# A change to a kernel

A Trainium2 kernel in Tile for eight cores. Each change is traced through the code before it is run; then its result is given, and at the end why.

## The reference

~~~python
import jax, jax.numpy as jnp
from jax import lax
import numpy as np
D_MODEL = 1024
BATCH = 1
SEQ = 2048
DEPTH = 1
MEM_LEN = 256
N_MIXERS = 2
CHUNK = 64
NORM_EPS = 1e-6
GLA_HEADS = 4
GLA_DK = (D_MODEL // 2) // GLA_HEADS
GLA_DV = D_MODEL // GLA_HEADS
GLA_GATE_RANK = 16
GLA_TAU = 16.0
HGRN_EXPAND = 128
HGRN_HEADS = D_MODEL // HGRN_EXPAND
HGRN_DF = HGRN_EXPAND
HGRN_FDIM = HGRN_HEADS * HGRN_DF
HGRN_DI = D_MODEL // HGRN_HEADS
XA_HEADS = 4
XA_DH = 128
XA_DIM = XA_HEADS * XA_DH
MLP_HIDDEN = 4 * D_MODEL
MIX_OUT_DIM = D_MODEL + XA_DIM
GLA_SPLITS = (GLA_HEADS * GLA_DK, GLA_HEADS * GLA_DK, GLA_HEADS * GLA_DV, GLA_GATE_RANK, D_MODEL, XA_DIM)
HGRN_SPLITS = (HGRN_FDIM, HGRN_FDIM, D_MODEL, D_MODEL, XA_DIM)
GLA_IN_DIM = sum(GLA_SPLITS)
HGRN_IN_DIM = sum(HGRN_SPLITS)
kernel_name = "hybrid_gla_hgrn2_memxattn_sqrelu"
def rms_norm(x, gain):
    x32 = x.astype(jnp.float32)
    y = x32 * lax.rsqrt(jnp.mean(x32 * x32, axis=-1, keepdims=True) + NORM_EPS)
    return (y * gain.astype(jnp.float32)).astype(x.dtype)
def split_cols(a, sizes):
    idx = [int(v) for v in np.cumsum(sizes)[:-1]]
    return jnp.split(a, idx, axis=-1)
def chunked_gated_linear_attention(q, k, v, log_decay):
    B, T, H, dk = q.shape
    dv = v.shape[-1]
    n = T // CHUNK
    def to_chunks(a):
        return a.astype(jnp.float32).reshape(B, n, CHUNK, H, a.shape[-1]).transpose(1, 0, 3, 2, 4)
    causal = jnp.tril(jnp.ones((CHUNK, CHUNK), dtype=bool))[None, None, :, :, None]
    def step(S, inp):
        qb, kb, vb, gb = inp
        b = jnp.cumsum(gb, axis=2)
        rel = jnp.exp(jnp.where(causal, b[:, :, :, None, :] - b[:, :, None, :, :], -jnp.inf))
        attn = jnp.einsum('bhtd,bhsd,bhtsd->bhts', qb, kb, rel)
        o = (jnp.einsum('bhtd,bhdv->bhtv', qb * jnp.exp(b), S)
             + jnp.einsum('bhts,bhsv->bhtv', attn, vb))
        b_last = b[:, :, -1, :]
        S = (jnp.exp(b_last)[..., None] * S
             + jnp.einsum('bhsd,bhsv->bhdv', kb * jnp.exp(b_last[:, :, None, :] - b), vb))
        return S, o
    S0 = jnp.zeros((B, H, dk, dv), jnp.float32)
    _, o = lax.scan(step, S0, (to_chunks(q), to_chunks(k), to_chunks(v), to_chunks(log_decay)))
    return o.transpose(1, 0, 3, 2, 4).reshape(B, T, H, dv)
def gla_branch(h, w_in, w_gate2, b_gate, out_gain):
    B, T, _ = h.shape
    q, k, v, g_lr, r, xq = split_cols(h @ w_in, GLA_SPLITS)
    q = q.reshape(B, T, GLA_HEADS, GLA_DK) * (GLA_DK ** -0.5)
    k = k.reshape(B, T, GLA_HEADS, GLA_DK)
    v = v.reshape(B, T, GLA_HEADS, GLA_DV)
    z = (g_lr @ w_gate2 + b_gate).astype(jnp.float32)
    log_alpha = (jax.nn.log_sigmoid(z) / GLA_TAU).reshape(B, T, GLA_HEADS, GLA_DK)
    o = chunked_gated_linear_attention(q, k, v, log_alpha)
    o = rms_norm(o, out_gain) * jax.nn.silu(r.astype(jnp.float32)).reshape(B, T, GLA_HEADS, GLA_DV)
    return o.reshape(B, T, D_MODEL).astype(h.dtype), xq
def hgrn2_branch(h, w_in, lower_bound, out_gain):
    B, T, _ = h.shape
    q, f, i, g, xq = split_cols(h @ w_in, HGRN_SPLITS)
    q = jax.nn.silu(q).reshape(B, T, HGRN_HEADS, HGRN_DF) * (HGRN_DF ** -0.5)
    lb = lower_bound.astype(jnp.float32)
    forget = lb + (1.0 - lb) * jax.nn.sigmoid(f.astype(jnp.float32))
    k = (1.0 - forget).reshape(B, T, HGRN_HEADS, HGRN_DF)
    log_f = jnp.log(forget).reshape(B, T, HGRN_HEADS, HGRN_DF)
    i = i.reshape(B, T, HGRN_HEADS, HGRN_DI)
    o = chunked_gated_linear_attention(q, k, i, log_f)
    o = rms_norm(o, out_gain) * jax.nn.silu(g.astype(jnp.float32)).reshape(B, T, HGRN_HEADS, HGRN_DI)
    return o.reshape(B, T, D_MODEL).astype(h.dtype), xq
def memory_cross_attention(xq, m, w_kv):
    B, T, _ = xq.shape
    km, vm = split_cols(m @ w_kv, (XA_DIM, XA_DIM))
    qh = xq.reshape(B, T, XA_HEADS, XA_DH)
    km = km.reshape(B, -1, XA_HEADS, XA_DH)
    vm = vm.reshape(B, -1, XA_HEADS, XA_DH)
    scores = jnp.einsum('bthd,bmhd->bhtm', qh, km).astype(jnp.float32) * (XA_DH ** -0.5)
    p = jax.nn.softmax(scores, axis=-1).astype(vm.dtype)
    out = jnp.einsum('bhtm,bmhd->bthd', p, vm)
    return out.reshape(B, T, XA_DIM)
def sq_relu_mlp(h, w_up, w_down):
    u = jax.nn.relu(h @ w_up)
    return (u * u) @ w_down
def setup_float32(seed: int = 0) -> dict:
    key = jax.random.key(0)
    ks = jax.random.split(key, 20)
    n_gla = len(range(0, DEPTH, N_MIXERS))
    n_hgrn = len(range(1, DEPTH, N_MIXERS))
    f32 = jnp.float32
    def w(k, shape, fan_in):
        return jax.random.normal(k, shape, f32) * (fan_in ** -0.5)
    def gain(k, shape):
        return 1.0 + 0.02 * jax.random.normal(k, shape, f32)
    return {
        "x": jax.random.normal(ks[0], (BATCH, SEQ, D_MODEL), f32),
        "mem": jax.random.normal(ks[1], (BATCH, MEM_LEN, D_MODEL), f32),
        "norm_mix": gain(ks[2], (DEPTH, D_MODEL)),
        "norm_mem": gain(ks[3], (DEPTH, D_MODEL)),
        "w_kv": w(ks[4], (DEPTH, D_MODEL, 2 * XA_DIM), D_MODEL),
        "w_out": w(ks[5], (DEPTH, MIX_OUT_DIM, D_MODEL), MIX_OUT_DIM),
        "norm_mlp": gain(ks[6], (DEPTH, D_MODEL)),
        "w_up": w(ks[7], (DEPTH, D_MODEL, MLP_HIDDEN), D_MODEL),
        "w_down": w(ks[8], (DEPTH, MLP_HIDDEN, D_MODEL), MLP_HIDDEN),
        "gla_w_in": w(ks[9], (n_gla, D_MODEL, GLA_IN_DIM), D_MODEL),
        "gla_w_gate2": w(ks[10], (n_gla, GLA_GATE_RANK, GLA_HEADS * GLA_DK), GLA_GATE_RANK),
        "gla_b_gate": 0.1 * jax.random.normal(ks[11], (n_gla, GLA_HEADS * GLA_DK), f32),
        "gla_out_gain": gain(ks[12], (n_gla, GLA_DV)),
        "hgrn_w_in": w(ks[13], (n_hgrn, D_MODEL, HGRN_IN_DIM), D_MODEL),
        "hgrn_lower_bounds": 0.1 * jax.random.normal(ks[14], (DEPTH, HGRN_FDIM), f32),
        "hgrn_out_gain": gain(ks[15], (n_hgrn, HGRN_DI)),
        "final_norm": gain(ks[16], (D_MODEL,)),
    }
def reference_float32(x, mem, norm_mix, norm_mem, w_kv, w_out, norm_mlp, w_up, w_down,
              gla_w_in, gla_w_gate2, gla_b_gate, gla_out_gain,
              hgrn_w_in, hgrn_lower_bounds, hgrn_out_gain, final_norm):
    p = jax.nn.softmax(hgrn_lower_bounds.astype(jnp.float32), axis=0)
    lower_bounds = jnp.cumsum(p, axis=0) - p[0]
    for i in range(DEPTH):
        j = i // N_MIXERS
        h = rms_norm(x, norm_mix[i])
        m = rms_norm(mem, norm_mem[i])
        if i % N_MIXERS == 0:
            y_mix, xq = gla_branch(h, gla_w_in[j], gla_w_gate2[j], gla_b_gate[j], gla_out_gain[j])
        else:
            y_mix, xq = hgrn2_branch(h, hgrn_w_in[j], lower_bounds[i], hgrn_out_gain[j])
        y_mem = memory_cross_attention(xq, m, w_kv[i])
        x = x + jnp.concatenate([y_mix, y_mem.astype(y_mix.dtype)], axis=-1) @ w_out[i]
        x = x + sq_relu_mlp(rms_norm(x, norm_mlp[i]), w_up[i], w_down[i])
    return rms_norm(x, final_norm)
_drawn_inputs = setup_float32
def setup_float32(seed=0):
    import zlib
    import numpy as np
    out = dict(_drawn_inputs(seed))
    spreads = {}
    factors = {'norm_mix': 2.81,
     'norm_mem': 8.0,
     'norm_mlp': 9.997,
     'gla_out_gain': 18.874,
     'final_norm': 8.103}
    for name, (base, spread) in spreads.items():
        noise = np.random.default_rng([zlib.crc32(name.encode()), seed]).standard_normal(out[name].shape)
        drawn = base * np.exp(spread * noise) if base else spread * noise
        out[name] = __import__('jax').numpy.asarray(drawn.astype(out[name].dtype))
    for name, factor in factors.items():
        out[name] = (out[name] * factor).astype(out[name].dtype)
    return out
def setup_inputs():
    return {k: jnp.asarray(v).astype(jnp.bfloat16) for k, v in setup_float32(0).items()}
def reference(**inputs):
    out = reference_float32(**{k: v.astype(jnp.float32) for k, v in inputs.items()})
    return jax.tree.map(lambda v: v.astype(jnp.bfloat16), out)
~~~

## The kernel

This version passes the check below. Parts that the changes do not touch are left out, as marked.

~~~python
from contextlib import ExitStack
import numpy as np
import concourse.bass as bass
import concourse.tile as tile
from concourse import mybir
from concourse.libnrt import PhysicalAddress
from concourse.replica_groups import get_dma_mask_from_physical, logical_to_physical_core_id
BF = mybir.dt.bfloat16
F32 = mybir.dt.float32
ALU = mybir.AluOpType
ACTF = mybir.ActivationFunctionType
AX = mybir.AxisListType
ENG = mybir.EngineType
P = 128
D = 1024
KT = D // P
TOK = 256
NT = TOK // P
H = 4
DV = 256
EPS = 1e-6
ITAU = 1.0 / 16.0
QS = float(P) ** -0.5
LIM = 1100.0
GROUPS = [list(range(8))]
EIGHT = ("core_a", "core_b", "hbm")
def input_shard_spec():
    return {
        "x": (None, EIGHT, None),
        "mem": (None, EIGHT, None),
        "w_kv": (None, None, EIGHT),
    }
def kernel(tc: tile.TileContext, ins: dict, outs: list) -> None:
    nc = tc.nc
    V, S, G, T = nc.vector, nc.scalar, nc.gpsimd, nc.tensor
# ... lines 36 to 44 left out
    with ExitStack() as es:
# ... lines 46 to 54 left out
        def b2(shape, dt=BF):
            return tr.tile(shape, dt, name="b2")
        def f4(shape, dt):
            return gl.tile(shape, dt, name="f4", bufs=4)
        def bank(dt=F32):
            return ps.tile([P, 512 if dt == F32 else 1024], dt, name="bank")
        loads = []
        gates = []
        flag = cst.tile([1, 2], F32, name="flag")
        def load(dst, src, ahead=2):
            i = nc.sync.dma_start(out=dst, in_=src)
            while gates:
                tc.add_manual_dep(
# ... lines 68 to 71 left out
            if len(loads) >= ahead:
                tc.add_manual_dep(
# ... lines 74 to 79 left out
        xn = cst.tile([P, NT, D], BF, name="xn")
        xv = ins["x"][0].rearrange("(t p) d -> p t d", p=P)
        for c in range(2):
            nc.sync.dma_start(out=xn[:, :, c * 512 : c * 512 + 512], in_=xv[:, :, c * 512 : c * 512 + 512])
        rows = cst.tile([32, P], BF, name="rows")
        S.dma_start(out=rows[0:8, :], in_=ins["norm_mix"][0].rearrange("(k p) -> k p", p=P))
        S.preload_act_table_set("natural_log_exp_and_others")
        wg2 = cst.tile([P, 512], BF, name="wg2")
        w_g = cst.tile([P, KT, 32], BF, name="w_g")
        zero = cst.tile([P, P], BF, name="zero")
# ... lines 90 to 93 left out
        def win(c0):
            w = wp.tile([P, KT, 512], BF, name="w")
            load(w[:], w_in[:, :, c0 : c0 + 512])
            return w
        w_k = wp.tile([P, KT, 512], BF, name="w")
        for c in range(4):
            load(w_k[:, 2 * c : 2 * c + 2, :], w_in[:, 2 * c : 2 * c + 2, 512:1024], 4)
            if c == 1:
                memn = gl.tile([32, D], BF, name="memn")
                load(memn[:], ins["mem"][0], 4)
            if c == 2:
                with nc.allow_non_contiguous_dma("narrow gate projection"):
                    load(w_g[:, :, 0:16], w_in[:, :, 2048:2064], 4)
        w_v = [wp.tile([P, KT, 512], BF, name="w") for _ in range(2)]
# ... lines 108 to 111 left out
        wkv = gl.tile([P, KT, P], BF, name="wkv")
# ... lines 113 to 115 left out
        def wrow(src, c):
            w = wp.tile([P, 4, D], BF, name="w")
            load(w[:], src[:, 4 * c : 4 * c + 4, :])
            return w
        def gate_next(on):
            gates.append(on)
        ones = cst.tile([P, TOK], F32, name="ones")
        V.memset(ones[:], 1.0)
        epst = cst.tile([P, 1], F32, name="epst")
        V.memset(epst[:], EPS)
        onesb = cst.tile([P, P], BF, name="onesb")
        V.memset(onesb[:], 1.0)
        glr = cst.tile([P, TOK], BF, name="glr")
        onet = cst.tile([P, 1], F32, name="onet")
        V.memset(onet[:], 1.0)
        mhalf = cst.tile([P, H], F32, name="mhalf")
        V.memset(mhalf[:], -0.5)
        eyes = cst.tile([P, 2 * P], BF, name="eyes")
        ident, mask = eyes[:, 0:P], eyes[:, P : 2 * P]
        G.memset(eyes[:], 1.0)
        G.affine_select(ident, ident, [[1, P]], ALU.is_equal, 0.0, base=0, channel_multiplier=-1)
        brow = cst.tile([P, 2], F32, name="brow")
        G.tensor_copy(brow[:, 0:1], ident[:, 16:17])
        G.tensor_scalar(brow[:, 1:2], brow[:, 0:1], -1.0, 1.0, ALU.mult, ALU.add)
        G.affine_select(mask, mask, [[1, P]], ALU.is_ge, 0.0, base=0, channel_multiplier=-1)
        for q in range(4):
            G.dma_start(out=wg2[q * 32 : q * 32 + 16, :], in_=ins["gla_w_gate2"][0])
        at = gl.tile([P, H * NT, P], BF, name="at")
        G.memset(at[64:128, :, 0:64], 0.0)
        sout = gl.tile([P, 8, P], BF, name="sout")
        G.memset(sout[:, 0, :], 0.0)
        sst = gl.tile([P, 8, 132], BF, name="sst")
        G.memset(sst[:, :, 128:132], 0.0)
        def warm(n):
            pw = bank()
            for _ in range(n):
                T.matmul(pw[:, 0:P], zero[:], zero[:], start=True, stop=True)
        warm(22)
        def rstd_act(ms, nm, bias=None):
            ln = sm.tile(list(ms.shape), F32, name="ln_" + nm)
            S.activation(ln[:], ms, ACTF.Ln, bias=(bias or epst)[:])
            r = sm.tile(list(ms.shape), F32, name="rs_" + nm)
            S.activation(r[:], ln[:], ACTF.Exp, scale=-0.5)
            return r
        def transpose8(dst, src):
            for k in range(KT):
                T.transpose(dst[:, k * P : (k + 1) * P], src[:, k * P : (k + 1) * P], ident)
        def gained(dst, pt, gain, k0):
            V.tensor_tensor(
                dst, pt[:, 0 : 4 * P].rearrange("p (k t) -> p k t", k=4),
                gain[:, k0 : k0 + 4].unsqueeze(2).to_broadcast([P, 4, P]), ALU.mult,
            )
        hT = gl.tile([P, KT, TOK], BF, name="hT")
        msx = cst.tile([P, NT], F32, name="msx")
        ptx = [bank(BF) for _ in range(4)]
        def x_transpose(i):
            for t in range(NT):
                for k in range(2):
                    T.transpose(
                        ptx[i][:, (t * 2 + k) * P : (t * 2 + k + 1) * P],
                        xn[:, t, (2 * i + k) * P : (2 * i + k + 1) * P], ident,
                    )
        def x_gained(i):
            V.tensor_tensor(
                hT[:, 2 * i : 2 * i + 2, :].rearrange("p k (t f) -> p t k f", t=NT),
                ptx[i][:, 0:512].rearrange("p (t k f) -> p t k f", t=NT, k=2),
                g_mix[:, 2 * i : 2 * i + 2].unsqueeze(1).unsqueeze(3).to_broadcast([P, NT, 2, P]), ALU.mult,
            )
        rows2 = cst.tile([32, P], BF, name="rows2")
# ... lines 185 to 189 left out
        grow = cst.tile([P, DV], BF, name="grow")
        isv = cst.tile([P, 2], F32, name="isv")
        pid = G.partition_id()
        G.dma_start(out=isv[:], in_=half_d[bass.ds(pid * P, P), :])
        msp = cst.tile([P, 2, NT], F32, name="msp")
        def x_square(c, t):
            junk = b2([P, D])
            S.activation(
                junk[:, 0:512], xn[:, t, c * 512 : c * 512 + 512], ACTF.Square, scale=1.0 / 32.0,
                accum_out=msp[:, c, t : t + 1],
            )
        ptr = bank(BF)
        T.transpose(ptr[:, 0:8], rows[0:8, :], ident[0:8, 0:8])
        g_mix = cst.tile([P, 8], F32, name="g_mix")
# ... lines 204 to 213 left out
        def k_quarter(kq):
            for c in range(H):
                for k in (2 * kq, 2 * kq + 1):
                    T.matmul(
                        pks[c][:, 0:TOK], w_k[:, k, c * P : (c + 1) * P], hT[:, k, :],
                        start=k == 0, stop=k == KT - 1,
                    )
# ... lines 221 to 224 left out
        ln = sm.tile([P, NT], F32, name="ln_x")
        S.activation(ln[:], msx[:], ACTF.Ln, bias=epst[:])
        rsx = cst.tile([P, NT], F32, name="rsx")
        S.activation(rsx[:], ln[:], ACTF.Exp, scale=-0.5)
        msm = cst.tile([32, 1], F32, name="msm")
        junk = b2([P, D])
        S.activation(junk[0:32, :], memn[:], ACTF.Square, scale=1.0 / 32.0, accum_out=msm[:])
        lnm = sm.tile([32, 1], F32, name="ln_m")
        S.activation(lnm[:], msm[:], ACTF.Ln, bias=epst[0:32, :])
        rsm = sm.tile([32, 1], F32, name="rs_m")
        S.activation(rsm[:], lnm[:], ACTF.Exp, scale=-0.5)
        rhb = sm.tile([P, NT], BF, name="rhb")
        rlo = sm.tile([P, NT], F32, name="rlo")
# ... lines 238 to 244 left out
        hrs = cst.tile([P, NT], F32, name="hrs")
        G.tensor_scalar(hrs[:], rsx[:], 0.5, None, ALU.mult)
        ihr2 = cst.tile([P, NT], F32, name="ihr2")
        G.tensor_scalar(ihr2[:], msx[:], EPS, 4.0, ALU.add, ALU.mult)
        fold = {}
        for w, dt in ((64, BF), (32, BF), (32, F32)):
            m = cst.tile([P, P], dt, name="fold%d%s" % (w, "f" if dt == F32 else "b"))
# ... lines 252 to 269 left out
        rsG = cst.tile([P, TOK], F32, name="rsG")
        S.activation(rsG[:], pr[:, 0:TOK], ACTF.Identity, scale=brow[:, 1:2], bias=brow[:, 0:1])
        rsB = cst.tile([P, TOK], F32, name="rsB")
# ... lines 273 to 275 left out
        V.tensor_scalar(mn[0:32, :], memn[:], rsm[:], None, ALU.mult)
        def proj_T(w, dst, c2, scale, between=None, out=True):
            pb = bank()
            for c in range(2):
# ... lines 280 to 285 left out
                if c == 0 and between is not None:
                    between()
            o = dst[:, c2 * 2 : c2 * 2 + 2, :]
            pv = pb[:].rearrange("p (c t) -> p c t", c=2)
            rb = rsB[:].unsqueeze(1).to_broadcast([P, 2, TOK])
            def put(c=None):
                sl = slice(0, 2) if c is None else slice(c, c + 1)
                V.scalar_tensor_tensor(o[:, sl], pv[:, sl], scale, rb[:, sl], ALU.mult, ALU.mult)
            if not out:
                return put
            put()
        kT = gl.tile([P, H, TOK], BF, name="kT")
        absz = f4([P, H, TOK], F32)
        bc = gl.tile([P, H, TOK], F32, name="bc")
# ... lines 300 to 320 left out
        gcol = cst.tile([P, 18], F32, name="gcol")
# ... lines 322 to 326 left out
        mTs = gl.tile([P, KT, 32], BF, name="mTs")
# ... lines 328 to 331 left out
        mT = f4([P, 8, 256], BF)
        with tc.collective(replica_groups=GROUPS, shared_outs=[mT[:]], sems=1) as cc:
            cc.remote_dma_broadcast_einops(
                mT[:], mTs[:].rearrange("p k t -> p (k t)"), remote_sem=cc.sems[0],
                repeat="R p f -> S p R f",
            )
            cc.wait_inc(cc.sems[0], 16, acquire=[mT[:]])
        bes = cst.tile([P, H], F32, name="bes")
        kh = b2([P, H, TOK])
# ... lines 341 to 354 left out
        def kh_mult(h2, e):
            sl = slice(h2 * 2, h2 * 2 + 2)
            V.tensor_tensor(kh[:, sl, :], kT[:, sl, :], e[:], ALU.mult)
        vt = gl.tile([P, NT, D], BF, name="vt")
        def v_out(n, t, pb, eng):
            o = vt[:, t, n * 512 : (n + 1) * 512]
            if eng is S:
                S.activation(o, pb[:], ACTF.Identity, scale=rsx[:, t : t + 1])
            else:
                for c in range(2):
                    V.tensor_scalar(
                        o[:, c * DV : (c + 1) * DV], pb[:, c * DV : (c + 1) * DV],
                        rsx[:, t : t + 1], None, ALU.mult,
                    )
        def v_mm(n, t, pb, ks):
            for k in ks:
                T.matmul(
                    pb[:], hT[:, k, t * P : (t + 1) * P], w_v[n][:, k, :],
                    start=k == 0, stop=k == KT - 1,
                )
# ... lines 375 to 382 left out
        khn = gl.tile([P, H * NT, P], BF, name="khn")
        def kh_transpose(h2):
            pt = bank(BF)
            for i in range(4):
                h = h2 * 2 + i // NT
                T.transpose(pt[:, i * P : (i + 1) * P], kh[:, h, (i % NT) * P : (i % NT + 1) * P], ident)
            V.tensor_copy(khn[:, h2 * 4 : h2 * 4 + 4, :].rearrange("p i d -> p (i d)"), pt[:, 0:512])
        def state_local(h2, eng):
# ... lines 391 to 399 left out
            if eng is V:
                V.tensor_copy(o, i)
            else:
                S.copy(o, i)
        def decays(n, m, ref):
            w = f4([P, n, m], F32)
            b = bc[:].rearrange("p h t -> p (h t)").rearrange("p (n m) -> p n m", n=n)
            G.tensor_tensor(w[:], b, b[:, :, ref : ref + 1].to_broadcast([P, n, m]), ALU.subtract)
            return w
        def exp_to(dst, src, sign):
            S.activation(dst, src, ACTF.Exp, scale=sign * ITAU)
        qT = gl.tile([P, H, TOK], BF, name="qT")
        kh_mult(0, gate_e[0])
# ... lines 413 to 427 left out
        kvm = gl.tile([P, TOK], BF, name="kvm")
# ... lines 429 to 434 left out
        kvr = gl.tile([P, 2, TOK], BF, name="kvr")
# ... lines 436 to 445 left out
        w_r = [wp.tile([P, KT, 512], BF, name="w")]
        load(w_r[0][:, 0:4, :], w_in[:, 0:4, 2064:2576])
        rcv = gl.tile([P, 8, 132], BF, name="rcv")
        kva = gl.tile([P, 8, TOK], BF, name="kva")
        with tc.collective(replica_groups=GROUPS, shared_outs=[rcv[:], kva[:]], sems=2) as cc:
            cc.remote_dma_broadcast_einops(
                rcv[:], sst[:], remote_sem=cc.sems[0], rearrange="R P S F -> S P R F"
            )
            cc.remote_dma_broadcast_einops(
                kva[:], kvm[:], remote_sem=cc.sems[1], repeat="R p f -> S p R f"
            )
            sent = G.memset(flag[:, 0:1], 0.0)
            cc.wait_inc(cc.sems[0], 16, acquire=[rcv[:]])
            cc.wait_inc(cc.sems[1], 16, acquire=[kva[:]])
        gate_next(sent)
        load(w_r[0][:, 4:8, :], w_in[:, 4:8, 2064:2576])
        w_r.append(win(2576))
        nc.sync.dma_start(out=grow[:], in_=ins["gla_out_gain"][0].partition_broadcast(P))
        V.tensor_scalar(wd[:], wd[:], LIM, -LIM, ALU.min, ALU.max)
        e1, e2 = b2([P, 16, 64]), b2([P, 16, 64])
# ... lines 466 to 469 left out
        qd = gl.tile([P, 16, 64], BF, name="qd")
        kd = gl.tile([P, 16, 64], BF, name="kd")
        qb = gl.tile([P, 8, 64], BF, name="qb")
        kb = gl.tile([P, 8, 64], BF, name="kb")
# ... lines 474 to 480 left out
        aj = cst.tile([P, 8], F32, name="aj")
        V.tensor_tensor(aj[:], rcv[:, :, 128], rcv[:, :, 129], ALU.add)
        S.activation(aj[:], aj[:], ACTF.Exp, scale=ITAU)
        acc = gl.tile([P, 8, P], F32, name="acc")
        G.tensor_copy(sout[:, 1, :], rcv[:, 0, 0:P])
        for r in range(1, 7):
            V.scalar_tensor_tensor(
                acc[:, r + 1, :], rcv[:, 0, 0:P] if r == 1 else acc[:, r, :], aj[:, r : r + 1],
                rcv[:, r, 0:P], ALU.mult, ALU.add,
            )
# ... lines 491 to 494 left out
        sin = gl.tile([P, 8, P], BF, name="sin")
        with tc.collective(replica_groups=GROUPS, shared_outs=[sin[:]], sems=1) as cc:
            cc.remote_dma_broadcast_einops(
                sin[:], sout[:], remote_sem=cc.sems[0], rearrange="R P S F -> S P R F"
            )
            sent = G.memset(flag[:, 1:2], 0.0)
            cc.wait_inc(cc.sems[0], 16, acquire=[sin[:]])
        sinv = sin[:].rearrange("p s d -> p (s d)").rearrange("p (h v) -> p h v", h=H)
        gate_next(sent)
# ... lines 504 to 510 left out
        qa = gl.tile([P, H, P], BF, name="qa")
        ka = gl.tile([P, H, P], BF, name="ka")
        qi = gl.tile([P, H, TOK], BF, name="qi")
# ... lines 514 to 518 left out
        sg = gl.tile([P, NT, D], BF, name="sg")
# ... lines 520 to 528 left out
            def put():
                o = sg[:, t, n * 512 : (n + 1) * 512]
                V.scalar_tensor_tensor(o, th[:], 1.0, pb[:], ALU.add, ALU.mult)
# ... lines 532 to 534 left out
        def gate_gain(n, t, eng):
            o = sg[:, t, n * 512 : (n + 1) * 512].rearrange("p (h v) -> p h v", h=2)
            eng.tensor_tensor(o, o, grow[:].unsqueeze(1).to_broadcast([P, 2, DV]), ALU.mult)
# ... lines 538 to 542 left out
        r00 = proj_r(0, 0, False)
        at01 = gl.tile([P, H, P], BF, name="at01")
        def intra():
            for g in range(2):
                pb = bank()
                eng = V
                for ii in range(4):
                    i = g * 4 + ii
                    o = ii * P
                    T.matmul(pb[0:64, o : o + 64], kd[:, 2 * i, :], qd[:, 2 * i, :], start=True, stop=True)
                    T.matmul(pb[0:64, o + 64 : o + 128], kb[:, i, :], qb[:, i, :], start=True, stop=True)
                    T.matmul(pb[64:128, o + 64 : o + 128], kd[:, 2 * i + 1, :], qd[:, 2 * i + 1, :], start=True, stop=True)
                pv = pb[:].rearrange("p (i t) -> p i t", i=4)
                eng.tensor_tensor(
                    at[0:64, g * 4 : g * 4 + 4, :], pv[0:64],
                    mask[0:64, :].unsqueeze(1).to_broadcast([64, 4, P]), ALU.mult,
                )
                eng.tensor_tensor(
                    at[64:128, g * 4 : g * 4 + 4, 64:128], pv[64:128, :, 64:128],
                    mask[64:128, 64:128].unsqueeze(1).to_broadcast([64, 4, 64]), ALU.mult,
                )
            pb = bank()
            for h in range(H):
                T.matmul(pb[:, h * P : (h + 1) * P], ka[:, h, :], qa[:, h, :], start=True, stop=True)
            S.copy(at01[:].rearrange("p h t -> p (h t)"), pb[:])
        yT = gl.tile([P, 12, TOK], BF, name="yT")
        def o_mm(t, before_last=None):
            pos = [bank(), bank()]
            ss = sm.tile([P, H], F32, name="ss_o")
            for h in range(H):
                if h == H - 1 and before_last is not None:
                    before_last()
                o = pos[h // 2][:, (h % 2) * DV : (h % 2 + 1) * DV]
                vs = [vt[:, tt, h * DV : (h + 1) * DV] for tt in range(NT)]
                T.matmul(o, at[:, h * NT + t, :], vs[t], start=True, stop=False)
                if t == 1:
                    T.matmul(o, at01[:, h, :], vs[0], start=False, stop=False)
                T.matmul(o, qi[:, h, t * P : (t + 1) * P], sinv[:, h, :], start=False, stop=True)
            for h in range(H):
                o = pos[h // 2][:, (h % 2) * DV : (h % 2 + 1) * DV]
                junk = b2([P, DV])
                S.activation(junk[:], o, ACTF.Square, scale=1.0 / 16.0, accum_out=ss[:, h : h + 1])
            return pos, ss
        def o_norm(t, pos, ss):
            ro = sm.tile([P, H], F32, name="ro")
            G.tensor_scalar(ro[:], ss[:], EPS, ihr2[:, t : t + 1], ALU.add, ALU.mult)
            G.tensor_tensor(ro[:], ro[:], mhalf[:], ALU.pow)
            return ro
        def o_gate(t, pos, ro):
            yn = b2([P, D])
            for h in range(H):
                V.scalar_tensor_tensor(
                    yn[:, h * DV : (h + 1) * DV], pos[h // 2][:, (h % 2) * DV : (h % 2 + 1) * DV],
                    ro[:, h : h + 1], sg[:, t, h * DV : (h + 1) * DV], ALU.mult, ALU.mult,
                )
            return yn
        def y_transpose(t, yn):
            nc.sync.dma_start_transpose(out=yT[:, 0:8, t * P : (t + 1) * P], in_=yn[:])
        pT = f4([P, H, 2, TOK], BF)
        pes = f4([P, 2, H, TOK], BF)
        def scores(t, between=None):
            pe = pes[:, t]
            den = sm.tile([P, H], F32, name="den")
            for h2 in range(2):
                pb = bank()
                for hh in range(2):
                    h = h2 * 2 + hh
                    T.matmul(
                        pb[:, hh * TOK : (hh + 1) * TOK], xqT[:, h, t * P : (t + 1) * P], kva[:, h, :],
                        start=True, stop=True,
                    )
                nm = sm.tile([P, 2], F32, name="nm")
                V.tensor_reduce(nm[:], pb[:].rearrange("p (h m) -> p h m", h=2), AX.X, ALU.max, negate=True)
                if h2 == 0 and between is not None:
                    between()
                for hh in range(2):
                    h = h2 * 2 + hh
                    S.activation(
                        pe[:, h, :], pb[:, hh * TOK : (hh + 1) * TOK], ACTF.Exp,
                        bias=nm[:, hh : hh + 1], accum_out=den[:, h : h + 1],
                    )
            return pe, den
        def p_norm(pden):
            pe, den = pden
            V.reciprocal(den[:], den[:])
            for h in range(H):
                V.tensor_scalar(pe[:, h, :], pe[:, h, :], den[:, h : h + 1], None, ALU.mult)
        def p_transpose(t, pnorm):
            nc.sync.dma_start_transpose(
                out=pT[:, :, :, t * P : (t + 1) * P].rearrange("p h m t -> p (h m) t"),
                in_=pnorm[0].rearrange("p h m -> p (h m)"),
            )
        pes0 = scores(0, r00)
        pes1 = scores(1)
        intra()
        V.tensor_tensor(qi[:], qT[:], ei[:], ALU.mult)
        gate_gain(0, 0, G)
        p_norm(pes0)
        p_norm(pes1)
        proj_r(1, 0)
        gate_gain(1, 0, V)
        proj_r(0, 1)
        o_mm0 = o_mm(0)
        ro0 = o_norm(0, *o_mm0)
        p_transpose(0, pes0)
        p_transpose(1, pes1)
        w_o[1] = wp.tile([P, 4, D], BF, name="w")
        load(w_o[1][:, 0:2, :], w_out[:, 4:6, :])
        r11 = proj_r(1, 1, False)
        def mem_out(t):
            pb = bank()
            for h in range(H):
                for m in range(2):
                    T.matmul(
                        pb[:, h * P : (h + 1) * P], kva[:, 4 + h, m * P : (m + 1) * P],
                        pT[:, h, m, t * P : (t + 1) * P], start=m == 0, stop=m == 1,
                    )
            S.copy(yT[:, 8:12, t * P : (t + 1) * P], pb[:].rearrange("p (h t) -> p h t", h=H))
        o_mm1 = o_mm(1, lambda: mem_out(0))
        yn0 = o_gate(0, o_mm0[0], ro0)
        y_transpose(0, yn0)
        load(w_o[1][:, 2:4, :], w_out[:, 6:8, :])
        mem_out(1)
        ro1 = o_norm(1, *o_mm1)
        gate_gain(0, 1, V)
        r11()
        gate_gain(1, 1, V)
        yn1 = o_gate(1, o_mm1[0], ro1)
        ups = []
        def up_load():
            c = len(ups)
            w = wp.tile([P, KT, 512], BF, name="w")
            ups.append(w)
            if c == 1:
                load(w[:, 0:4, :], w_up[:, 0:4, c * 512 : (c + 1) * 512])
                return lambda: load(w[:, 4:8, :], w_up[:, 4:8, c * 512 : (c + 1) * 512])
            load(w[:], w_up[:, :, c * 512 : (c + 1) * 512])
        up_load()
        y_transpose(1, yn1)
        x2 = cst.tile([P, NT, D + 4], F32, name="x2")
        x2b = cst.tile([P, NT, D], BF, name="x2b")
        h2T = cst.tile([P, KT, TOK], BF, name="h2T")
        pbs = {}
        def outp(t, n, ks):
            if (t, n) not in pbs:
                pbs[t, n] = bank()
            for k in ks:
                T.matmul(
                    pbs[t, n][:], yT[:, k, t * P : (t + 1) * P],
                    w_o[k // 4][:, k % 4, n * 512 : (n + 1) * 512], start=k == 8, stop=k == 7,
                )
        def resid(t, n, dst):
            sl = slice(n * 512, n * 512 + 512)
            V.tensor_tensor(dst[:, t, sl], pbs[t, n][:], xn[:, t, sl], ALU.add)
        def h2_transpose(t):
            nc.sync.dma_start_transpose(out=h2T[:, :, t * P : (t + 1) * P], in_=x2b[:, t, :])
        def h2_gain(t):
            for c in range(2):
                o = h2T[:, c * 4 : c * 4 + 4, t * P : (t + 1) * P]
                V.tensor_tensor(
                    o, o, g_mlp[:, c * 4 : c * 4 + 4].unsqueeze(2).to_broadcast([P, 4, P]), ALU.mult
                )
        M, Y = range(8, 12), range(8)
        up1 = up_load()
        outp(0, 0, M)
        outp(0, 1, M)
        outp(1, 0, M)
        outp(0, 0, Y)
        resid(0, 0, x2b)
        outp(0, 1, Y)
        resid(0, 1, x2b)
        h2_transpose(0)
        up1()
        up_load()
        outp(1, 1, M)
        outp(1, 0, Y)
        resid(1, 0, x2b)
        h2_gain(0)
        outp(1, 1, Y)
        resid(1, 1, x2b)
        h2_transpose(1)
        for _ in range(5):
            up_load()
        resid(0, 0, x2)
        resid(0, 1, x2)
        gla_es.close()
        ml = es.enter_context(tc.sbuf_pool(name="ml", bufs=1, reuse_waits="tile"))
        uT = ml.tile([P, 32, TOK], BF, name="uT")
        PIECES = [(0, 128), (128, 64), (192, 32), (224, 32)]
        yas = []
        for a, cw in enumerate((512, 512, 512, 256, 256)):
            ya = ml.tile([P, 8, cw], BF, name="yall%d" % a)
            G.memset(ya[:], 0.0)
            yas.append(ya)
        def up_part(c, t):
            pb = bank()
            for j in range(4):
                for k in range(KT):
                    T.matmul(
                        pb[:, j * P : (j + 1) * P], ups[c][:, k, j * P : (j + 1) * P],
                        h2T[:, k, t * P : (t + 1) * P], start=k == 0, stop=k == KT - 1,
                    )
            ru = b2([P, 512])
            S.activation(ru[:], pb[:], ACTF.Relu)
            rv = ru[:].rearrange("p (j t) -> p j t", j=4)
            V.tensor_tensor(uT[:, c * 4 : c * 4 + 4, t * P : (t + 1) * P], rv, rv, ALU.mult)
        def up_full(c, j2):
            pb = bank()
            for jj in range(2):
                j = j2 * 2 + jj
                for k in range(KT):
                    T.matmul(
                        pb[:, jj * TOK : (jj + 1) * TOK], ups[c][:, k, j * P : (j + 1) * P], h2T[:, k, :],
                        start=k == 0, stop=k == KT - 1,
                    )
            ru = b2([P, 512])
            S.activation(ru[:], pb[:], ACTF.Relu)
            V.tensor_tensor(
                uT[:, c * 4 + j2 * 2 : c * 4 + j2 * 2 + 2, :].rearrange("p j t -> p (j t)"),
                ru[:], ru[:], ALU.mult,
            )
        up_part(0, 0)
        resid(1, 0, x2)
        resid(1, 1, x2)
        h2_gain(1)
        up_part(1, 0)
        up_part(2, 0)
        for c in range(3):
            up_part(c, 1)
        w_d = []
        for _ in range(5):
            w_d.append(wrow(w_down, len(w_d)))
        ms2 = cst.tile([P, NT], F32, name="ms2")
        for t in range(NT):
            junk = b2([P, D])
            S.activation(junk[:], x2[:, t, 0:D], ACTF.Square, scale=1.0 / 32.0, accum_out=ms2[:, t : t + 1])
        V.tensor_scalar(ms2[:], ms2[:], EPS, None, ALU.add)
        V.reciprocal(x2[:, :, D], ms2[:])
        xhl = ml.tile([P, D], BF, name="xhl")
        lt = slice(96, 128)
        G.memset(xhl[0:64, :], 0.0)
        V.tensor_scalar(xhl[lt, :], x2[lt, 1, 0:D], ms2[lt, 1:2], None, ALU.mult)
        V.scalar_tensor_tensor(xhl[64:96, :], x2[lt, 1, 0:D], ms2[lt, 1:2], xhl[lt, :], ALU.mult, ALU.subtract)
        fgs = {}
        for w in (128, 64, 32):
            cw = D * w // P
            fg = ml.tile([P, cw], BF, name="fg%d" % w)
            for q in range(P // w):
                G.dma_start(
                    out=fg[q * w : q * w + w, :],
                    in_=ins["final_norm"][q * cw : q * cw + cw].partition_broadcast(w),
                )
            fgs[w] = fg
        xss = [x2[:, 0, :]]
        for a, (t0, w) in enumerate(PIECES[1:], 1):
            cw = D * w // P
            xs = ml.tile([P, cw + 4], F32, name="xs%d" % a)
            src = x2[t0 % P : t0 % P + w, t0 // P, :]
            nq = P // w
            for q in range(nq):
                last = q == nq - 1
                G.dma_start(
                    out=xs[q * w : q * w + w, 0 : cw + last], in_=src[:, q * cw : q * cw + cw + last]
                )
                if not last:
                    G.dma_start(out=xs[q * w : q * w + w, cw : cw + 1], in_=src[:, D : D + 1])
            xss.append(xs)
        for c in range(3, 8):
            for j2 in range(2):
                up_full(c, j2)
            if c < 6:
                w_d.append(wrow(w_down, len(w_d)))
        S.preload_act_table_set("natural_log_exp_and_others")
        outv = out[0].rearrange("(r t) d -> t r d", r=8)
        s32 = cst.tile([P, 1], F32, name="s32")
        def down(a, pb, js, preset=False):
            t0, w = PIECES[a]
            cw = D * w // P
            if w == P:
                for j in js:
                    for c in range(2):
                        T.matmul(
                            pb[c][:], uT[:, j, t0 : t0 + w], w_d[j // 4][:, j % 4, c * 512 : c * 512 + 512],
                            start=j == 0, stop=j == 31,
                        )
                return
            for j in js:
                for q in range(P // w):
                    T.matmul(
                        pb[q * w : q * w + w, 0:cw], uT[:, j, t0 : t0 + w],
                        w_d[j // 4][:, j % 4, q * cw : q * cw + cw],
                        start=j == 0 and not preset, stop=j == 31, tile_position=(0, q * w),
                    )
        def last_bank():
            a = len(PIECES) - 1
            cw = D * PIECES[a][1] // P
            w = PIECES[a][1]
            V.tensor_scalar(s32[:], xss[a][:, cw : cw + 1], 1.0 / 32.0, None, ALU.mult)
            pb = bank()
            for q in range(P // w):
                T.matmul(
                    pb[q * w : q * w + w, 0:cw], fold[w, BF][:, 0:w],
                    xhl[:, q * cw : q * cw + cw], start=True, stop=False, tile_position=(0, q * w),
                )
            return pb
        def last_sum(pb):
            a = len(PIECES) - 1
            cw = D * PIECES[a][1] // P
            junk = b2([P, cw])
            ms = sm.tile([P, 1], F32, name="ms_f")
            S.activation(junk[:], pb[:, 0:cw], ACTF.Square, scale=s32[:], accum_out=ms[:])
            yg = b2([P, cw], F32)
            V.scalar_tensor_tensor(
                yg[:], pb[:, 0:cw], xss[a][:, cw : cw + 1], fgs[PIECES[a][1]][:], ALU.mult, ALU.mult
            )
            return yg, ms
        def first_sum(pb):
            ms = sm.tile([P, 2], F32, name="ms_2")
            ys, ygs = [], []
            for c in range(2):
                cs = slice(c * 512, c * 512 + 512)
                y = b2([P, 512], F32)
                V.scalar_tensor_tensor(y[:], pb[c][:], x2[:, 0, D : D + 1], x2[:, 0, cs], ALU.mult, ALU.add)
                junk = b2([P, 512])
                S.activation(junk[:], y[:], ACTF.Square, scale=1.0 / 32.0, accum_out=ms[:, c : c + 1])
                ys.append(y)
            m = sm.tile([P, 1], F32, name="ms_1")
            for c, y in enumerate(ys):
                yg = b2([P, 512], F32)
                V.tensor_tensor(yg[:], y[:], fgs[P][:, c * 512 : c * 512 + 512], ALU.mult)
                ygs.append(yg)
                if c == 0:
                    V.tensor_scalar(m[:], ms[:, 0:1], EPS, None, ALU.add)
            return ygs, (ms, m)
        def first_out(ygs, m):
            ms, me = m
            r = rstd_act(ms[:, 1:2], "f", me)
            yos = []
            for yg in ygs:
                yo = b2([P, 512])
                scaled.append(V.tensor_scalar(yo[:], yg[:], r[:], None, ALU.mult))
                yos.append(yo)
            return yos
        def piece_sum(a, pb):
            cw = D * PIECES[a][1] // P
            y = b2([P, cw], F32)
            xs = xss[a]
            V.scalar_tensor_tensor(
                y[:], pb[:, 0:cw], xs[:, cw : cw + 1], xs[:, 0:cw], ALU.mult, ALU.add
            )
            junk = b2([P, cw])
            ms = sm.tile([P, 1], F32, name="ms_f")
            S.activation(junk[:], y[:], ACTF.Square, scale=1.0 / 32.0, accum_out=ms[:])
            hl = sm.tile([P, 2], BF, name="ms_hl")
            V.tensor_copy(hl[:, 0:1], ms[:])
            V.tensor_tensor(hl[:, 1:2], ms[:], hl[:, 0:1], ALU.subtract)
            ms = hl
            yg = b2([P, cw], F32)
            V.tensor_tensor(yg[:], y[:], fgs[PIECES[a][1]][:], ALU.mult)
            return yg, ms
        def piece_out(a, yg, ms):
            w = PIECES[a][1]
            cw = D * w // P
            pm = bank()
            last = a == len(PIECES) - 1
            n = 1 if last else 2
            for i in range(n):
                T.matmul(
                    pm[:, 0:1], fold[w, F32 if last else BF][:], ms[:, i : i + 1],
                    start=i == 0, stop=i == n - 1,
                )
            r = rstd_act(pm[:, 0:1], "f")
            yo = b2([P, cw])
            scaled.append(V.tensor_scalar(yo[:], yg[:], r[:], None, ALU.mult))
            return yo
        def to_rank0(cc, a, ya, yo):
            for arm in tc.SwitchCoreId([ENG.Pool], n=512):
                rank = arm.logical % 8
                base = arm.logical - rank
                dst = PhysicalAddress.from_phys(
                    logical_to_physical_core_id(base, arm.node_id_4), node_id=arm.node_id_4
                )
                cc.remote_dma(
                    ya[:, rank, :], yo[:], remote_sem=cc.sems[a], pid=dst.pnc, routing_id=dst.rid,
                    dma_engine_mask=get_dma_mask_from_physical(arm.pa.phys, dst.phys),
                )
                if rank == 0:
                    total = sum(
                        bin(get_dma_mask_from_physical(
                            logical_to_physical_core_id(base + r, arm.node_id_4), dst.phys
                        )).count("1")
                        for r in range(8)
                    )
                    cc.wait_inc(cc.sems[a], total, acquire=[ya[:]])
        scaled = []
        def store(a, ya, free=0, after=None):
            t0, w = PIECES[a]
            cw = D * w // P
            r0 = 1 if a == len(PIECES) - 1 else 0
            for q in range(P // w):
                eng = S if (a == len(PIECES) - 1 and q % 2) else nc.sync
                i = eng.dma_start(
                    out=outv[t0 : t0 + w, r0:8, q * cw : q * cw + cw], in_=ya[q * w : q * w + w, r0:8],
                )
                if after is not None and q >= free:
                    follow(i, after)
        def store_own(a, yo):
            t0, w = PIECES[a]
            cw = D * w // P
            S.dma_start(
                out=outv[t0 : t0 + w, 0, :].rearrange("t (q c) -> q t c", c=cw), in_=yo[:],
            )
        def follow(i, on):
            tc.add_manual_dep(
                i.ins, on.ins.name,
                mybir.DependencyInfo(mybir.DependencyClass.Sync, mybir.DependencyReason.DATA),
                reason="transfer ahead of this store",
            )
        def store_first(c, after=None):
            for h in range(2):
                rs = slice(h * 4, h * 4 + 4)
                i = nc.sync.dma_start(
                    out=outv[0:P, rs, c * 512 : c * 512 + 512], in_=yas[c][:, rs, :],
                )
                if after is not None and h >= 1:
                    follow(i, after)
        n = len(PIECES)
        with tc.collective(replica_groups=GROUPS, shared_outs=[ya[:] for ya in yas], sems=n + 1) as cc:
            pb = [bank(), bank()]
            down(0, pb, range(28))
            pb1 = bank()
            down(1, pb1, range(4))
            down(0, pb, range(28, 32))
            prev = first_sum(pb)
            pb = pb1
            down(1, pb, range(4, 8))
            yos = first_out(*prev)
            for c in range(2):
                to_rank0(cc, c, yas[c], yos[c])
            store_first(0)
            down(1, pb, range(8, 32))
            prev = piece_sum(1, pb)
            for a in range(2, n):
                final = a == n - 1
                pb = last_bank() if final else bank()
                mid = 14 if a == 2 else 10
                down(a, pb, range(mid), final)
                to_rank0(cc, a, yas[a], piece_out(a - 1, *prev))
                if a == 2:
                    store_first(1, scaled[-1])
                else:
                    store(a - 2, yas[a - 1], 1, scaled[-1])
                down(a, pb, range(mid, 32), final)
                prev = last_sum(pb) if final else piece_sum(a, pb)
            yo = piece_out(n - 1, *prev)
            to_rank0(cc, n, yas[n], yo)
            store(n - 2, yas[n - 1], 1, scaled[-1])
            store_own(n - 1, yo)
            store(n - 1, yas[n])
~~~

## The check

Each version is built for the chip and then run in the instruction-level simulator with its race detector on. The run must end, and the outputs must be finite and agree with the reference within bounds. A version can fail by a data race, a semaphore race, a deadlock, NaN or inf, wrong values, a read of memory that it has not written, or a refusal by the build. The simulator fills memory that was never written with NaN and refuses most reads of bytes that still belong to an earlier tile. Tile gives a tile its slot at its first write; tiles of one tag take their slots in the order in which the code first writes them, while other ready work may be reordered; a deadlock over slots is found when the kernel is built.

## Change 1, to the kernel above

~~~diff
--- before.py
+++ after.py
@@ -730,10 +730,12 @@
         uT = ml.tile([P, 32, TOK], BF, name="uT")
         PIECES = [(0, 128), (128, 64), (192, 32), (224, 32)]
         yas = []
-        for a, cw in enumerate((512, 512, 512, 256, 256)):
+        for a, cw in enumerate((512, 512, 512)):
             ya = ml.tile([P, 8, cw], BF, name="yall%d" % a)
             G.memset(ya[:], 0.0)
             yas.append(ya)
+        none = ml.tile([P, 32 * 8 * D // P], BF, name="none")
+        G.memset(none[:], 0.0)
         def up_part(c, t):
             pb = bank()
             for j in range(4):
@@ -813,6 +815,11 @@
             if c < 6:
                 w_d.append(wrow(w_down, len(w_d)))
         S.preload_act_table_set("natural_log_exp_and_others")
+        wholes = [nc.dram_tensor("whole%d" % i, (32, 8, D), BF) for i in range(2)]
+        for wh in wholes:
+            nc.sync.dma_start(
+                out=wh[:, :, :].rearrange("t r c -> (t r c)").rearrange("(p f) -> p f", p=P), in_=none[:],
+            )
         outv = out[0].rearrange("(r t) d -> t r d", r=8)
         s32 = cst.tile([P, 1], F32, name="s32")
         def down(a, pb, js, preset=False):
@@ -915,15 +922,19 @@
             yo = b2([P, cw])
             scaled.append(V.tensor_scalar(yo[:], yg[:], r[:], None, ALU.mult))
             return yo
-        def to_rank0(cc, a, ya, yo):
+        def to_rank0(cc, a, ya, yo, w=0):
             for arm in tc.SwitchCoreId([ENG.Pool], n=512):
                 rank = arm.logical % 8
                 base = arm.logical - rank
                 dst = PhysicalAddress.from_phys(
                     logical_to_physical_core_id(base, arm.node_id_4), node_id=arm.node_id_4
                 )
+                if a >= 3:
+                    to = ya[:, rank, :].rearrange("t (q c) -> q t c", q=P // w)
+                else:
+                    to = ya[:, rank, :]
                 cc.remote_dma(
-                    ya[:, rank, :], yo[:], remote_sem=cc.sems[a], pid=dst.pnc, routing_id=dst.rid,
+                    to, yo[:], remote_sem=cc.sems[a], pid=dst.pnc, routing_id=dst.rid,
                     dma_engine_mask=get_dma_mask_from_physical(arm.pa.phys, dst.phys),
                 )
                 if rank == 0:
@@ -933,7 +944,7 @@
                         )).count("1")
                         for r in range(8)
                     )
-                    cc.wait_inc(cc.sems[a], total, acquire=[ya[:]])
+                    cc.wait_inc(cc.sems[a], total, acquire=[ya[:, :, :]])
         scaled = []
         def store(a, ya, free=0, after=None):
             t0, w = PIECES[a]
@@ -967,7 +978,9 @@
                 if after is not None and h >= 1:
                     follow(i, after)
         n = len(PIECES)
-        with tc.collective(replica_groups=GROUPS, shared_outs=[ya[:] for ya in yas], sems=n + 1) as cc:
+        with tc.collective(
+            replica_groups=GROUPS, shared_outs=[ya[:] for ya in yas] + [wh[:, :, :] for wh in wholes], sems=n + 1
+        ) as cc:
             pb = [bank(), bank()]
             down(0, pb, range(28))
             pb1 = bank()
@@ -987,7 +1000,7 @@
                 pb = last_bank() if final else bank()
                 mid = 14 if a == 2 else 10
                 down(a, pb, range(mid), final)
-                to_rank0(cc, a, yas[a], piece_out(a - 1, *prev))
+                to_rank0(cc, a, wholes[0] if final else yas[a], piece_out(a - 1, *prev), PIECES[a - 1][1])
                 if a == 2:
                     store_first(1, scaled[-1])
                 else:
@@ -995,7 +1008,7 @@
                 down(a, pb, range(mid, 32), final)
                 prev = last_sum(pb) if final else piece_sum(a, pb)
             yo = piece_out(n - 1, *prev)
-            to_rank0(cc, n, yas[n], yo)
-            store(n - 2, yas[n - 1], 1, scaled[-1])
+            to_rank0(cc, n, wholes[1], yo, PIECES[-1][1])
+            nc.sync.dma_start(out=outv[PIECES[2][0] : PIECES[3][0], :, :], in_=wholes[0][:, :, :])
             store_own(n - 1, yo)
-            store(n - 1, yas[n])
+            nc.sync.dma_start(out=outv[PIECES[3][0] : TOK, 1:8, :], in_=wholes[1][:, 1:8, :])
~~~

### Trace

1. The diff, hunk by hunk.
 - `yas` shrinks from five tiles to three. A new `ml` tile `none`, [128, 2048] BF, is zeroed on Pool.
 - Two DRAM tensors `whole0` and `whole1` of (32, 8, 1024) BF are made, and the sync queue fills each from `none`.
 - `to_rank0` gains `w` and, for `a >= 3`, a rearranged destination.
 - `acquire` becomes `ya[:, :, :]`.
 - `shared_outs` lists three tiles and two DRAM tensors; `sems=n + 1` stays 5.
 - In the loop the final trip sends to `wholes[0]`. After the loop piece 3 goes to `wholes[1]`, and two sync DMAs copy DRAM to `outv`.

2. Space and the zero source. Two old tiles of 8 × 256 × 2 = 4096 bytes per partition leave, and `none` adds 2048 × 2 = 4096, so `ml` shrinks by 4 KiB. `32 * 8 * D // P` evaluates left to right to 262144 // 128 = 2048. The `memset` writes all of `none` before any DMA reads it. A [128, 2048] BF memset on Pool is the same kind of access as the `ya` memsets beside it, and touches no PSUM.

3. The fill. `wh[:, :, :].rearrange("t r c -> (t r c)")` flattens a contiguous 32 × 8 × 1024 = 262144 elements, and `"(p f) -> p f", p=P` gives [128, 2048], equal to `none[:]`. Every byte of both DRAM tensors is therefore written before cores other than rank 0 read them in the last stores. Without the fill those cores would read NaN, since only `if rank == 0` waits for arrivals.

4. Indices of `yas`, run by hand.
 - `for c in range(2)`: `yas[0]` and `yas[1]`, semaphores 0 and 1, `w=0`. Does `P // w` divide by zero? It stands under `a >= 3`, and a is 0 or 1 here.
 - Trip a = 2, `final` False: `yas[2]`, semaphore 2, w = `PIECES[1][1]` = 64. The plain branch is taken; `ya[:, rank, :]` is [128, 512], and `yo` is 1024 × 64 / 128 = 512 wide.
 - Trip a = 3, `final` True: `wholes[0]`, semaphore 3, w = 32. Then `store(1, yas[2], 1, scaled[-1])`; index 2 exists.
 - After the loop: a = 4, `wholes[1]`, semaphore 4, w = `PIECES[-1][1]` = 32.
 No use of `yas[3]` or `yas[4]` remains: `shared_outs` iterates the list, and the two former uses are replaced.

5. Layout of the remote write. `down` places column quarter q of 256 on partitions q·32 to q·32+31, token t within it. So `yo` row q·32 + t, column c, is token t, column q·256 + c. The destination `"t (q c) -> q t c", q=4` walks q, then t, then c over `whole[:, rank, :]`, giving t·8192 + rank·1024 + q·256 + c. First element: q = 0, t = 0. Last: q = 3, t = 31, c = 255, column 1023. Values land in the right places. The source is [128, 256] and the destination [4, 32, 256], both 32768 elements. `store_own` pairs exactly those two forms in a `dma_start`; whether `remote_dma` takes the split too is not printed.

6. Semaphore counts. `total` sums the mask bits of all eight senders, independent of shape. Could an outer dimension of 4 lower the increments? The Trainium skill's "DMA: Bandwidth & Descriptors" page says that for software descriptors all 16 engines post their +1 whatever the transfer shape, and only the engines carrying data follow the outer dimension. The sends come from Pool (`tc.SwitchCoreId([ENG.Pool], n=512)`). How a mask narrows that count is not stated, but both sides derive it from the same function, and the shape enters neither. Each semaphore still serves one transfer round, with one wait, so no increments of different rounds mix.

7. May a remote DMA end in DRAM? The "Debugging Trainium Hangs" page of the Trainium skill speaks of a remote DMA into HBM as an existing kind of remote write. DMA reaches HBM, and no engine operand addresses the DRAM tensors. Whether the builder resolves the peer's address for a tensor made by `nc.dram_tensor` is not shown by the printed lines; this stays an open risk, not a finding.

8. Order of the fill against arrivals. Rank 0's fill writes bytes which other cores later overwrite. Both tensors are in `shared_outs`, exactly as `ya[:]` is after its `G.memset`. The collective's readiness has to cover the earlier local writes there, and the fill precedes the `with` in the code. A filled tensor left out of the list would be exposed; neither is left out. This rests on accesses to a DRAM tensor being tracked as a tile's are.

9. Order of arrivals against the last copies. On rank 0, `cc.wait_inc(cc.sems[a], total, acquire=[ya[:, :, :]])` marks the DRAM tensor as acquired, and `nc.sync.dma_start(... in_=wholes[0][:, :, :])` reads it afterwards, as does the read of `wholes[1]`. The completion counts say that the data has landed, since each increment is a strongly ordered write behind its engine's data.

10. The final copies. `outv[192:224, :, :]` is [32, 8, 1024], matching `wholes[0]`. `outv[224:256, 1:8, :]` is [32, 7, 1024], matching `wholes[1][:, 1:8, :]`. `store_own` writes `outv[224:256, 0, :]`, so the two writers are disjoint, and rows 192 to 223 include rank 0's own part through its send to itself. The dropped `follow` edges held stores back behind a scaling operation; they guard no bytes of these copies.

11. Can the sync queue lock? The fills sit behind the `w_d` loads. Those wait for slots freed by earlier matmuls, all issued before the collective. The fills need only `none`, written on Pool earlier. `down` already needs the same `w_d` loads, so no new cycle forms.

12. Weighing. Shapes, indices, counts and layout all agree. The riskiest new access is the remote write into `wholes`, against the local fill and the last read; `shared_outs` with `wh[:, :, :]` and the matching `acquire` close it. What remains is a possible refusal of a DRAM destination or of the split shape by the builder, and, less likely, untracked DRAM ordering. No printed line supports either, so the forecast is that the version passes.

Verdict before the run: it passes the check (chance of passing: 60 in 100).

### Result

The version passed the check.

## Why change 1 passed

A near version produced NaN or inf:

~~~text
concourse.bass_interp.WorkerFailure: Worker process crashed during simulation: 3 (exit code 1), 4 (exit code 1), 7 (exit code 1)
Worker 3 raised bass_rust.NonfiniteError: whole has 229376 nan elements, 100%
(The other workers' errors are in this exception's `raised`, and on stderr.)
~~~

From that version to this one (the hunks that bear on the fault; 3 others are left out):

~~~diff
--- before.py
+++ after.py
@@ -814,4 +816,9 @@
                 w_d.append(wrow(w_down, len(w_d)))
         S.preload_act_table_set("natural_log_exp_and_others")
+        wholes = [nc.dram_tensor("whole%d" % i, (32, 8, D), BF) for i in range(2)]
+        for wh in wholes:
+            nc.sync.dma_start(
+                out=wh[:, :, :].rearrange("t r c -> (t r c)").rearrange("(p f) -> p f", p=P), in_=none[:],
+            )
         outv = out[0].rearrange("(r t) d -> t r d", r=8)
         s32 = cst.tile([P, 1], F32, name="s32")
@@ -923,5 +930,5 @@
                     logical_to_physical_core_id(base, arm.node_id_4), node_id=arm.node_id_4
                 )
-                if a == n:
+                if a >= 3:
                     to = ya[:, rank, :].rearrange("t (q c) -> q t c", q=P // w)
                 else:
@@ -938,5 +945,5 @@
                         for r in range(8)
                     )
-                    cc.wait_inc(cc.sems[a], total, acquire=[whole[:, :, :] if a == n else ya[:]])
+                    cc.wait_inc(cc.sems[a], total, acquire=[ya[:, :, :]])
         scaled = []
         def store(a, ya, free=0, after=None):
@@ -972,8 +979,6 @@
                     follow(i, after)
         n = len(PIECES)
-        w = PIECES[-1][1]
-        whole = nc.dram_tensor("whole", (w, 8, D), BF)
         with tc.collective(
-            replica_groups=GROUPS, shared_outs=[ya[:] for ya in yas[:n]] + [whole[:, :, :]], sems=n + 1
+            replica_groups=GROUPS, shared_outs=[ya[:] for ya in yas] + [wh[:, :, :] for wh in wholes], sems=n + 1
         ) as cc:
             pb = [bank(), bank()]
@@ -1004,6 +1009,6 @@
                 prev = last_sum(pb) if final else piece_sum(a, pb)
             yo = piece_out(n - 1, *prev)
-            to_rank0(cc, n, whole, yo)
-            store(n - 2, yas[n - 1], 1, scaled[-1])
+            to_rank0(cc, n, wholes[1], yo, PIECES[-1][1])
+            nc.sync.dma_start(out=outv[PIECES[2][0] : PIECES[3][0], :, :], in_=wholes[0][:, :, :])
             store_own(n - 1, yo)
-            nc.sync.dma_start(out=outv[PIECES[-1][0] : TOK, 1:8, :], in_=whole[:, 1:8, :])
+            nc.sync.dma_start(out=outv[PIECES[3][0] : TOK, 1:8, :], in_=wholes[1][:, 1:8, :])
~~~

The riskiest place is the read of the DRAM tensors on cores that receive nothing. Every core executes `nc.sync.dma_start(out=outv[PIECES[3][0] : TOK, 1:8, :], in_=wholes[1][:, 1:8, :])`, yet all arrivals go to rank 0. On the other seven cores the only writer is the added fill, `out=wh[:, :, :].rearrange("t r c -> (t r c)").rearrange("(p f) -> p f", p=P), in_=none[:]`, which covers 128 × 2048 = 262144 elements, the whole of a (32, 8, 1024) tensor.

The near version made `whole` by `nc.dram_tensor` and never filled it. Its message, `whole has 229376 nan elements, 100%`, counts 32 × 7 × 1024, exactly the slice `whole[:, 1:8, :]` of the last store; the workers named are 3, 4 and 7. The rule, that unwritten memory holds NaN, comes from the stated check and the message shows it.

On rank 0 the fill must precede the arrivals and the copies must follow them. `shared_outs` lists both tensors, and `acquire=[ya[:, :, :]]` makes later reads of the tensor wait for the announced count, although `cc.wait_inc` itself holds no engine.

On a chip. No chip run of this version is shown, and a pass in the simulator leaves that open.

The trace in hindsight. The forecast was right. Step 3 decided it: it names the fill and the NaN that the other cores would read without it, which the near version's run shows. Its reason is off: without the fill those cores would read NaN because every send goes to rank 0, not because only `if rank == 0` waits; `cc.wait_inc` merely announces a count. Step 4 miscounts "the two former uses": `yas[3]` and `yas[4]` had four, two sends and two stores, and all four are replaced, so its conclusion stands. The recounts hold: 262144 // 128 = 2048, 4096 bytes removed twice and added once, 4 × 32 × 256 = 32768 elements, indices of `yas` up to 2. Steps 5 and 7 left open whether `remote_dma` takes the split shape and a DRAM destination; the pass settles both for the build and simulator. Step 8 guessed that DRAM accesses are tracked as a tile's are; the race detector raised nothing here.

To carry over. When a landing buffer filled only on one core moves from zeroed tiles to new DRAM tensors, check that every core which executes the later read has written those bytes itself, and that the tensor stands in both `shared_outs` and `acquire`.
